# A change to a kernel

A Trainium2 kernel in Tile. Each change is traced through the code before it is run; then its result is given, and at the end why.

## The inputs

From the reference program:

~~~python
D_MODEL = 1024
BATCH = 1
SEQ = 128
DEPTH = 1
DEC_BATCH = 1
DEC_SEQ = 512
PAST_LEN = 128
GRID_W = 64
ML_HEADS = 4
ML_DIM = 1024
ML_HEAD_DIM = ML_DIM // ML_HEADS
SC_DIM = 1024
CONV_W = 3
D_FF = 2816
CHUNK = 128
N_MOD = 9
N_DIR = 2
EPS = 1e-6
Q_OFF = 0
K_OFF = Q_OFF + ML_DIM
V_OFF = K_OFF + ML_DIM
O_OFF = V_OFF + ML_DIM
IG_OFF = O_OFF + ML_DIM
FG_OFF = IG_OFF + N_DIR * ML_HEADS
B_OFF = FG_OFF + N_DIR * ML_HEADS
C_OFF = B_OFF + SC_DIM
X_OFF = C_OFF + SC_DIM
GML_OFF = X_OFF + SC_DIM
GSC_OFF = GML_OFF + D_MODEL
IN_COLS = GSC_OFF + D_MODEL
kernel_name = "hybrid_mlstm_shortconv_diffusion_step"
_drawn_inputs = setup_inputs
def setup_inputs(seed: int = 0) -> dict:
    key = jax.random.key(seed)
    ks = jax.random.split(key, 24)
    f32 = jnp.float32
    D = D_MODEL
    def nrm(k, shape, s):
        return jax.random.normal(k, shape, f32) * s
    fbias = jnp.tile(jnp.linspace(3.0, 6.0, ML_HEADS, dtype=f32), N_DIR)
    return {
        'x_prompt': nrm(ks[0], (BATCH, SEQ, D), 1.0),
        'x_sample': nrm(ks[1], (DEC_BATCH, DEC_SEQ, D), 1.0),
        'state_C': nrm(ks[2], (DEC_BATCH, DEPTH, N_DIR, ML_HEADS, ML_HEAD_DIM, ML_HEAD_DIM), 0.5),
        'state_n': nrm(ks[3], (DEC_BATCH, DEPTH, N_DIR, ML_HEADS, ML_HEAD_DIM), 0.5),
        'state_m': nrm(ks[4], (DEC_BATCH, DEPTH, N_DIR, ML_HEADS), 1.0),
        'c': nrm(ks[5], (DEC_BATCH, D), 1.0),
        'c_ctx': nrm(ks[6], (D,), 1.0),
        'w_mod': nrm(ks[7], (DEPTH, D, N_MOD * D), 0.5 * D ** -0.5),
        'b_mod': nrm(ks[8], (DEPTH, N_MOD * D), 0.02),
        'norm_g': 1.0 + nrm(ks[9], (DEPTH, 3, D), 0.02),
        'ffn1_w1': nrm(ks[10], (DEPTH, D, 2 * D_FF), D ** -0.5),
        'ffn1_w2': nrm(ks[11], (DEPTH, D_FF, D), D_FF ** -0.5),
        'w_in': nrm(ks[12], (DEPTH, D, IN_COLS), D ** -0.5),
        'b_in': nrm(ks[13], (DEPTH, IN_COLS), 0.02).at[:, FG_OFF:B_OFF].add(fbias),
        'conv_w': nrm(ks[14], (DEPTH, CONV_W, SC_DIM), CONV_W ** -0.5),
        'conv_b': nrm(ks[15], (DEPTH, SC_DIM), 0.02),
        'ml_norm': 1.0 + nrm(ks[16], (DEPTH, ML_DIM), 0.02),
        'w_ml_out': nrm(ks[17], (DEPTH, ML_DIM, D), ML_DIM ** -0.5),
        'w_sc_out': nrm(ks[18], (DEPTH, SC_DIM, D), SC_DIM ** -0.5),
        'w_o': nrm(ks[19], (DEPTH, D, D), D ** -0.5),
        'ffn2_w1': nrm(ks[20], (DEPTH, D, 2 * D_FF), D ** -0.5),
        'ffn2_w2': nrm(ks[21], (DEPTH, D_FF, D), D_FF ** -0.5),
        'final_norm': 1.0 + nrm(ks[22], (D,), 0.02),
    }
def setup_inputs(seed=0):
    import zlib
    import numpy as np
    out = dict(_drawn_inputs(seed))
    spreads = {}
    factors = {'state_n': 5.871, 'state_m': 3.057, 'conv_b': 8.0, 'ml_norm': 8.0, 'final_norm': 2.824}
    for name, (base, spread) in spreads.items():
        noise = np.random.default_rng([zlib.crc32(name.encode()), seed]).standard_normal(out[name].shape)
        drawn = base * np.exp(spread * noise) if base else spread * noise
        out[name] = __import__('jax').numpy.asarray(drawn.astype(out[name].dtype))
    for name, factor in factors.items():
        out[name] = (out[name] * factor).astype(out[name].dtype)
    return out
~~~

## The kernel

This version passes the check below. Parts that the changes do not touch are left out, as marked.

~~~python
from contextlib import ExitStack
import concourse.bass as bass
import concourse.tile as tile
from concourse import mybir
from concourse._compat import with_exitstack
F32 = mybir.dt.float32
F32R = mybir.dt.float32r
AF = mybir.ActivationFunctionType
OP = mybir.AluOpType
P = 128
D = 1024
KT = 8
# ... lines 13 to 15 left out
NCH = T // P
DFF = 2816
NFF = DFF // P
NH = 4
# ... lines 20 to 35 left out
def mixer_step(ctx: ExitStack, tc: tile.TileContext, x_prompt, x_sample, state_C, state_n, state_m,
# ... lines 37 to 40 left out
    V, A, G, PE = nc.vector, nc.scalar, nc.gpsimd, nc.tensor
    pool = lambda name, **kw: tc.tile_pool(name=name, bufs=1, **kw)
    cst = ctx.enter_context(pool("cst"))
    ring = ctx.enter_context(pool("ring"))
# ... lines 45 to 71 left out
            rtile[n] = ring.tile([P, 1024], F32, name="wr", bufs=RAWB)
# ... lines 73 to 112 left out
    def run(prog):
        for el in prog:
# ... lines 115 to 122 left out
            for o in el["ops"]:
                o = dict(o, base=base, raws=[base + r for r in o["raws"]])
                mine.append(o)
# ... lines 126 to 132 left out
        for el in prog:
# ... lines 134 to 151 left out
    def weave(main, extra):
        n, m = len(main), len(extra)
        e = 0
        out = []
        for i, el in enumerate(main):
            el = dict(el, fill=[])
            out.append(el)
            while e < m and e * n < (i + 1) * m:
                if extra[e]["raws"] or out[-1] is not el:
                    out.append(extra[e])
                else:
                    el["fill"].append(extra[e])
                e += 1
        return out + extra[e:]
# ... lines 166 to 210 left out
    def pair_steps(order, ev, spare_v):
# ... lines 212 to 216 left out
        for name in order:
# ... lines 218 to 235 left out
            elif name == "S3":
                prod(name, S["c"], False)
                S["c22"] = t3()
                if spare_v:
# ... lines 240 to 247 left out
            else:
                prod(name, S["c"], False)
                late.append(lambda: ev(1, 0, S["c"][:, :HT]))
                late.append(lambda: ev(1, 1, S["c22"]))
            yield
    def pair_el(load1, load2, ev, e1=None, spare_v=False):
        po = pair_ops(e1=e1)
        def emit():
            nf = len(fill)
            for i, _ in enumerate(pair_steps(ORDER, ev, spare_v)):
                relax(7 - i)
                drain(nf - nf * (i + 1) // 7)
        return dict(element([load1, load2], [po[name] for name in ORDER], emit), pair=True)
    def tile_ops(nk, t=0):
        out = []
        for k0 in range(0, nk, 4):
            n = min(4, nk - k0) * P
            out.append({"raws": [0], "n": n,
# ... lines 266 to 278 left out
    def head_el(blocks, chain, work, mid=()):
# ... lines 280 to 283 left out
        def emit():
# ... lines 285 to 303 left out
            for k in range(KT):
                if k == 4:
                    for t in range(3):
                        w[t].append(op())
# ... lines 308 to 340 left out
    def halves_el(loads, nk, acts, ev, after):
        per = (nk + 3) // 4
        def emit():
# ... lines 344 to 347 left out
            for m in range(len(loads)):
                w = [op() for _ in range(per)]
                ws.append(w)
# ... lines 351 to 397 left out
    G.iota(jp, pattern=[[1, P]], base=0, channel_multiplier=-1)
# ... lines 399 to 414 left out
    at = 0
# ... lines 416 to 509 left out
    def mod_mid(ch, half):
        us, fs = mod_half(ch, half)
        els = []
        for i, (load, emit) in enumerate(us):
            def go(w, emit=emit, last=(i == 3)):
                emit(w)
                if last:
                    soon.append(fs[0])
                    lazy.extend(fs[1:])
            els.append(dict(element([load], [], go), calm=True))
        return els
    def mod_dve(ch, halves, wide):
        units = []
        for half in halves:
            hold_ = {}
            for kq in range(4):
                fns = []
                for i in range(2):
                    for k in range(2):
# ... lines 529 to 539 left out
                        fns.append(fn)
# ... lines 541 to 553 left out
                units.append((mod_load(ch, half, kq), fns, [red, fin] if kq == 3 else []))
        return units
    def with_units(main, units, spare=0):
# ... lines 557 to 560 left out
        for i, el in enumerate(main):
            el = dict(el, raws=list(el["raws"]), fill=list(el.get("fill", ())))
            now, post = post[:1], post[1:]
            while e < m and e * n < (i + 1) * m:
                load, fns, more = units[e]
                at_ = len(el["raws"])
                el["raws"].append(load)
                for j, fn in enumerate(fns):
# ... lines 569 to 573 left out
                    el["fill"].append(step(go))
# ... lines 575 to 577 left out
            out.append(el)
# ... lines 579 to 636 left out
    def diags(pieces):
        out = []
        for rc, c0, c1, dst in pieces:
            dg = tp.tile([P, P], F32, name="dg", bufs=6)
            V.tensor_scalar(dg[:, :c1 - c0], ident[:, c0:c1], rc, None, op0=OP.mult)
            out.append((dg, c1 - c0, dst))
# ... lines 643 to 717 left out
    def add_x(m, h, ps, g, last):
# ... lines 719 to 723 left out
        if last:
            SQ.append(lambda: square(m, h))
# ... lines 726 to 731 left out
    def ffn(w1, w2, g, lists, head_of, e1=None):
        head, els, f0 = [], [], 0
        for size in GROUPS:
            U = {}
            grp = []
            for j in range(size):
                sa = {}
                def ev(mi, h, src, sa=sa, j=j, U=U):
# ... lines 740 to 742 left out
                    else:
# ... lines 744 to 748 left out
                        lazy.append(put_u)
# ... lines 750 to 752 left out
                else:
                    grp.append(pair_el(*p, e1 if f0 == 0 else None))
# ... lines 755 to 760 left out
            if last:
                w2s.append(halves_el([ld(m) for m in range(2, KT)], size, acts,
                                     lambda m, h, ps: add_x(m + 2, h, ps, g, True), lists))
            els.append((grp, w2s))
# ... lines 765 to 823 left out
    def first_head(blocks):
# ... lines 825 to 841 left out
        def emit():
# ... lines 843 to 866 left out
            w[2].append(op())
# ... lines 868 to 871 left out
            def uncap():
                ptr["cap"] = 1 << 20
                for t in range(2):
                    w[t].append(op())
# ... lines 876 to 938 left out
    prog = [step(early_up), step(consts_in)] + [step(first(ch)) for ch in range(NCH)]
    prog += [step(first_rows), uel[0], step(consts_in2), step(rows_fn(0)), step(rows_fn(1))]
    sc_ = [step(first_scale(h, k)) for h, k in [(h, k) for h in (0, 1) for k in range(4)] +
           [(h, k) for h in (0, 1) for k in range(4, 8)]]
    prog += sc_[:3] + uel[1:2] + [step(early_low)] + sc_[3:6] + uel[2:3] + sc_[6:8] + uel[3:4] + fsc[:1] + sc_[8:10]
    prog += uel[4:5] + fsc[1:] + sc_[10:12] + uel[5:6] + sc_[12:14] + uel[6:7] + sc_[14:16] + uel[7:8] + fsh
    prog += [step(gain(0, SC1, 0, 4))]
    ptr["cap"] = 0
    head, els = ffn(ffn1_w1, ffn1_w2, G1, after_lists(1, SHM), first_head)
    prog += [head] + with_units(els[0][0], mod_units(G1)) + [step(lambda: relax(0)), step(half_gate(G1))]
# ... lines 949 to 953 left out
    prog.append(step(open_ma))
# ... lines 955 to 958 left out
    prog += with_units(main + w2s[:-1], mod_dve(SHM, (0, 1), ma_wide) + mod_dve(SCM, (0, 1), ma_wide) +
                   mod_dve(SH2, (0,), ma_wide), 2)
    prog += [step(gain(1, SCM)), step(lambda: PO["ma_x"].close()), w2s[-1]]
# ... lines 962 to 997 left out
    def open_h1():
        PO["h1"] = mx.enter_context(pool("h1"))
# ... lines 1000 to 1124 left out
    HD = [dict() for _ in range(NH)]
    def q_pair(h, nm_, off):
        S = HD[h]
        def ev(mi, hf, src):
            col0 = off + h * DH + mi * P
            if hf == 0 or (nm_, mi) not in S:
                if nm_ in "qk":
                    S[nm_, mi] = xp.tile([P, T], F32, name="x", bufs=KT)
                else:
                    S[nm_, mi] = PO["h1"].tile([P, T], F32, name=nm_, bufs=2)
# ... lines 1135 to 1144 left out
    def w_load_(h, ch):
        def f():
            w = HD[h]["w", ch] = PO["h1"].tile([P, 2, P], F32, name="wt", bufs=5)
# ... lines 1148 to 1157 left out
    def head_steps(h):
        S = HD[h]
        els = []
        add = lambda *fs: els.append(step(lambda: [f() for f in fs]))
# ... lines 1162 to 1252 left out
        def rs_begin():
            x = S["ss"]
            w = S["rs"] = PO["mlp"].tile([P, 2, NCH], F32, name="hrs")
# ... lines 1256 to 1259 left out
        def rs_iter():
            x, y, t = S["ss"], S["rs"][:, 0], S["rs"][:, 1]
# ... lines 1262 to 1264 left out
        def hnorm():
            for ch in range(NCH):
                V.tensor_scalar(S["hs"][:, ch, :], S["hs"][:, ch, :], S["rs"][:, 0, ch:ch + 1], None, op0=OP.mult)
# ... lines 1268 to 1279 left out
        none = lambda: None
        S["tail"] = [rs_iter, lambda: (rs_iter(), rs_iter()), hnorm, none, r_out(0), r_out(1)]
        out = HD[h - 1]["tail"] if h else [none] * 6
        add(begin, v_tok(0), out[0])
        add(w_add(h, 2), v_tok(1), w_load_(h, 4), out[1])
        add(w_exp(h, 0), out[2])
        add(w_exp(h, 1), w_add(h, 3), scores(0))
        add(w_exp(h, 2), w_add(h, 4), scores(1), v_tok(2))
        add(w_exp(h, 3), out[4], scores(2), k_tok(0, 0, 1))
        add(w_exp(h, 4), out[5], v_tok(3), scores(3))
        add(v_tok(4), hs_in, scores(4))
        add(num(0, 0), upd(0, 0), k_tok(1, 0))
        add(num(0, 1), sq_(0), upd(0, 1), k_tok(4, 1))
        add(num(1, 0), upd(1, 0))
        add(num(4, 1), upd(4, 1), k_tok(2, 0))
        add(num(2, 0), upd(2, 0), k_tok(3, 1))
        add(num(3, 1), upd(3, 1), k_tok(3, 0))
        add(num(3, 0), sq_(3), upd(3, 0), k_tok(2, 1))
        add(num(2, 1), sq_(2), upd(2, 1))
        add(num(4, 0), sq_(4))
        add(num(1, 1), sq_(1))
        add(rs_begin)
        if h + 1 == NH:
            add(S["tail"].pop(0))
            add(S["tail"].pop(0))
        if h + 1 < NH:
            for ch in range(4):
                els[13 + ch] = both(els[13 + ch], w_load_(h + 1, ch))
            for ch in range(2):
                els[16 + ch] = both(els[16 + ch], w_add(h + 1, ch))
        return els
    def both(el, f):
        return step(lambda: (el["emit"](), f()))
    def open_ml():
        PO["rw"].close()
        mp = PO["mlp"] = mx.enter_context(pool("mlp"))
        PO["vt"] = mp.tile([P, NCH, DH + 1], F32, name="vt")
        G.memset(PO["vt"][:, :, DH:], 1.0)
    def close_ml():
        mx.close()
    gd = dr.tile([KT, P, T], F32, name="gd")
    def gml_pair(m):
        def ev(mi, h, src):
            t = t3()
            A.activation(t, src, AF.Tanh, scale=0.5, bias=halves[:, HG, m + mi:m + mi + 1])
            G.dma_start(gd[m + mi][:, hsl(h)], t)
        return z_load(GML_OFF + m * P), z_load(GML_OFF + (m + 1) * P), ev
    CV = {}
    def cx_pair(m):
        def ev(mi, h, src):
            if mi == 0:
                CV["c", h] = t = t3()
                A.activation(t, src, AF.Identity, bias=bias(C_OFF + m * P))
                return
            u = CV["c", h]
            V.scalar_tensor_tensor(u, src, bias(X_OFF + m * P), u, op0=OP.add, op1=OP.mult)
            if h == 0:
                CV[m] = xp.tile([P, T], F32, name="x", bufs=KT)
            uc = CV[m][:, hsl(h)]
            w0, w2 = col("cw", m), col("cw", 2 * KT + m)
            def mid():
                A.activation(uc, u, AF.Identity, scale=col("cw", KT + m), bias=col("cb", m))
            def side(o, i, lo, hi, w):
                def f():
                    a, b = (o[:, :, 1:], i[:, :, :-1]) if lo else (o[:, :, :-1], i[:, :, 1:])
                    V.scalar_tensor_tensor(a, b, w, a, op0=OP.mult, op1=OP.add)
                return f
            segs = [(uc, u)] if h else [(uc[:, P:], u[:, P:])]
            segs = [(a.rearrange("p (r w) -> p r w", w=GW), b.rearrange("p (r w) -> p r w", w=GW))
                    for a, b in segs]
            if h == 0:
                segs.append((uc[:, None, :P], u[:, None, :P]))
            lazy.insert(h, mid)
            for o, i in segs:
                lazy.extend([side(o, i, True, False, w0), side(o, i, False, True, w2)])
        return z_load(C_OFF + m * P), z_load(X_OFF + m * P), ev
    h0 = head_q(0)
    chain, work = right_chain(1, SHM)
    prog.append(head_el([(gate_load, gate_ev)] + blocks_of(h0[0]) + blocks_of(h0[1]), chain, work,
                        mod_mid(GM, 0)))
# ... lines 1360 to 1371 stand in the diff
            jobs = [cx_pair(0), o_pair, cx_pair(1)]
        prog += weave([pair_el(*j) for j in jobs], head_steps(h))
    def n_out():
        p = aux()
        PE.transpose(p[:16, :P], nout, ident)
        t = tp.tile([16, P], F32, name="nrow")
        V.tensor_copy(t, p[:16, :P])
        G.dma_start(dap(new_n, 0, [[P, 16], [1, P]]), t)
    m2 = ExitStack()
    def open_m2():
        close_ml()
        PO["b"] = m2.enter_context(pool("b"))
    RB, PB, YB = {}, {}, {}
    def bpair():
        return (PO["b"].tile([P, HT], F32R, name="Bh", bufs=16), PO["b"].tile([P, HT], F32R, name="Bl", bufs=16))
    RT = {}
    def r_load(j):
        def f():
            RT[j] = xp.tile([P, T], F32, name="x", bufs=KT)
            G.dma_start(RT[j], rd[j])
        return f
    def r_in(j):
        def f():
            for h in range(2):
                hi, lo = RB[j, h] = bpair()
                raw_, g = RT[j][:, hsl(h)], halves[:, HM, j:j + 1]
                A.activation(hi, raw_, AF.Copy, scale=g)
                V.scalar_tensor_tensor(lo, raw_, g, f32(hi), op0=OP.mult, op1=OP.subtract)
        return f
    GM_T = {}
    def g_load(m):
        def f():
            GM_T[m] = xp.tile([P, T], F32, name="x", bufs=KT)
            G.dma_start(GM_T[m], gd[m])
        return f
    def ml_ev(m):
        def ev(h, ps):
            t = GM_T[m][:, hsl(h)]
            V.scalar_tensor_tensor(t, t, 1.0, ps, op0=OP.add, op1=OP.mult)
            if h == 1:
                G.dma_start(td[m], GM_T[m])
        return ev
    def bg_pair(m):
        def ev(mi, h, src):
            uc = CV[m + mi][:, hsl(h)]
            V.scalar_tensor_tensor(uc, src, bias(B_OFF + (m + mi) * P), uc, op0=OP.add, op1=OP.mult)
            def put_b():
                PB[m + mi, h] = bpair()
                split(uc, *PB[m + mi, h])
            lazy.append(put_b)
        return z_load(B_OFF + m * P), z_load(B_OFF + (m + 1) * P), ev
    GS = [None] * KT
    def gsc_pair(m):
        def ev(mi, h, src):
            if h == 0:
                GS[m + mi] = xp.tile([P, T], F32, name="x", bufs=KT)
            A.activation(GS[m + mi][:, hsl(h)], src, AF.Sigmoid, bias=bias(GSC_OFF + (m + mi) * P))
        return z_load(GSC_OFF + m * P), z_load(GSC_OFF + (m + 1) * P), ev
    TL = {}
    def t_in(m):
        def f():
            for h in range(2):
                TL[m, h] = t = t3()
                G.dma_start(t, td[m][:, hsl(h)])
        return f
    YO = (("11", "21"), ("T3", "T4"))
    def sc_ev(m):
        def ev(h, ps):
            g = GS[m][:, hsl(h)]
            t = TL[m, h]
            V.tensor_mul(g, ps, g)
            V.scalar_tensor_tensor(t, t, 0.5, g, op0=OP.mult, op1=OP.add)
            if h == 0:
                return
            for i in range(2):
                YB[m, i] = hpair(YO[i][m // 4])
                split(TL[m, i], *YB[m, i])
            if m:
                x_in(m - 1)
        return ev
    def x_in(m):
        X[m] = xp.tile([P, T], F32, name="x", bufs=KT)
        G.dma_start(X[m], xd[m])
    def m_wide():
        return [xp.tile([P, T], F32, name="x", bufs=KT)[:, :512]]
    def h_wide():
        return [hpool(o).tile([P, HT], F32, name="H" + o + "h", bufs=4)[:, :256] for o in ("T1", "T2")]
    def open_u2():
        m2.close()
        open_u()
    rs = list(HD[NH - 1]["tail"])
    for j in range(3):
        rs[j] = (lambda f, j: lambda: (f(), r_load(j)()))(rs[j], j)
# ... lines 1465 to 1471 stand in the diff
    prog.append(step(g_load(0)))
    prog += with_units(ml, mod_dve(GM, (1,), m_wide) + mod_dve(SH2, (1,), m_wide))
# ... lines 1474 to 1480 stand in the diff
    for m in range(KT - 1):
        sc[m]["fill"] = [step(t_in(m + 1))]
    wo = [plain_el(w_load(w_o, 0, KT, m * P, D), KT, y_acts, lambda h, ps, m=m: add_x(m, h, ps, GM, True))
          for m in range(5)]
    wo[0] = dict(wo[0], first=[lambda: x_in(KT - 1), open_u2])
    prog += with_units(sc + wo, mod_dve(SC2, (0, 1), h_wide) + mod_dve(G2, (1,), h_wide), 1)
    prog += [step(gain(2, SC2))]
    prog.append(halves_el([w_load(w_o, 0, KT, m * P, D) for m in range(5, KT)], KT, y_acts,
                          lambda m, h, ps: add_x(m + 5, h, ps, GM, True), after_lists(2, SH2)))
    FN, YT = [], {}
    def fn_in():
        for q in range(4):
            t = hpool(OPS_H[q]).tile([P, HT], F32, name="H" + OPS_H[q] + "h", bufs=4)
            G.dma_start(t[:, :256], dap(final_norm, q * 256, [[0, P], [1, 256]]))
            FN.append(t)
    def y_part(m, h):
        def f():
            p = aux()
            for i, a in enumerate(PIECES[h]):
                PE.transpose(p[:, i * P:(i + 1) * P], X[m][:, a:a + P], ident)
            q = m // 2
            for i in range(3):
                if h:
                    if m == 0:
                        YT[1, i] = ring.tile([P, 1024], F32, name="wr", bufs=RAWB)
                    V.tensor_mul(YT[1, i][:, m * P:(m + 1) * P], p[:, i * P:(i + 1) * P],
                                 FN[q][:, (m % 2) * P:(m % 2 + 1) * P])
                    continue
                if m % 2 == 0:
                    YT[h, i, q] = hpool(OPS_H[q]).tile([P, HT], F32,
                                                       name="H" + OPS_H[q] + "h", bufs=4)
                V.tensor_mul(YT[h, i, q][:, (m % 2) * P:(m % 2 + 1) * P], p[:, i * P:(i + 1) * P],
                             FN[q][:, (m % 2) * P:(m % 2 + 1) * P])
        return f
    def y_out():
        r = stats(0)
        for i, a in enumerate(PIECES[0]):
            for q in range(4):
                t = YT[0, i, q]
                if q % 2:
                    A.activation(t[:, :256], t[:, :256], AF.Copy, scale=r[:, i:i + 1])
                else:
                    V.tensor_scalar(t[:, :256], t[:, :256], r[:, i:i + 1], None, op0=OP.mult)
        for i, a in enumerate(PIECES[0]):
            p0 = 64 if i == 2 else 0
            for q in range(4):
                dst = dap(y_prompt, q * 256, [[D, P], [1, 256]]) if a == 0 else \
                    dap(y_sample, (a + p0 - P) * D + q * 256, [[D, P - p0], [1, 256]])
                nc.sync.dma_start(dst, YT[0, i, q][p0:, :256])
    def y_last():
        r = stats(1)
        for i in (0, 2, 1):
            t, a, n = YT[1, i], PIECES[1][i], 64 if i == 1 else P
            V.tensor_scalar(t[:, 384:], t[:, 384:], r[:, i:i + 1], None, op0=OP.mult)
            A.activation(t[:, :384], t[:, :384], AF.Copy, scale=r[:, i:i + 1])
            nc.sync.dma_start(dap(y_sample, (a - P) * D, [[D, n], [1, D]]), t[:n, :])
    YQ = []
    def y_after(h, i):
        while len(YQ) > 1:
            YQ.pop(0)()
    def y_rest():
        stats_first()
        while YQ:
            YQ.pop(0)()
    def y_queue(m, h):
        YQ.append(y_part(m, h))
        if m == KT - 1 and h == 0:
            YQ.append(y_out)
    PO["y"] = y_queue
    head, els = ffn(ffn2_w1, ffn2_w2, G2, y_after, lambda bl: head_el(bl, *right_chain(2, SH2), mod_mid(G2, 0)))
    prog += [head] + els[0][0] + [step(half_gate(G2))]
    for i in range(3):
        prog += els[i][1] + els[i + 1][0]
    prog += [step(fn_in), step(lambda: PO.update(yon=True))] + els[3][1]
    prog += [step(y_rest), step(y_last)]
    run(prog)
    PO["u_x"].close()
_INS = ['x_prompt', 'x_sample', 'state_C', 'state_n', 'state_m', 'c', 'c_ctx', 'w_mod', 'b_mod',
        'norm_g', 'ffn1_w1', 'ffn1_w2', 'w_in', 'b_in', 'conv_w', 'conv_b', 'ml_norm', 'w_ml_out',
        'w_sc_out', 'w_o', 'ffn2_w1', 'ffn2_w2', 'final_norm']
_OUTS = [(1, 128, 1024), (1, 512, 1024), (1, 1, 2, 4, 256, 256), (1, 1, 2, 4, 256), (1, 1, 2, 4)]
def kernel(**inputs):
# ... lines 1563 to 1567 left out
    for name in _INS:
        a = np.ascontiguousarray(inputs[name])
        arrays[f"in_{name}_dram"] = a
        args.append(nc.dram_tensor(f"in_{name}_dram", a.shape, mybir.dt.from_np(a.dtype),
                                   kind="ExternalInput").ap())
    for i, shape in enumerate(_OUTS):
        args.append(nc.dram_tensor(f"out_{i}_dram", shape, F32, kind="ExternalOutput").ap())
# ... lines 1575 to 1578 left out
~~~

## The check

Each version is built for the chip and then run in the instruction-level simulator with its race detector on. The run must end, and the outputs must be finite and agree with the reference within bounds. A version can fail by a data race, a semaphore race, a deadlock, NaN or inf, wrong values, a read of memory that it has not written, or a refusal by the build. The simulator fills memory that was never written with NaN and refuses most reads of bytes that still belong to an earlier tile. Tile gives a tile its slot at its first write; tiles of one tag take their slots in the order in which the code first writes them, while other ready work may be reordered; a deadlock over slots is found when the kernel is built.

## Change 1, to the kernel above

~~~diff
--- before.py
+++ after.py
@@ -1360,12 +1360,12 @@
     prog += [step(spill_x), step(close_u), step(halve), step(open_h1)]
     gate, NG = gates(), 38
     h1 = head_q(1)
-    prog += weave([pair_el(*j, spare_v=True) for j in (h0[2], gml_pair(0), h1[0], h1[1])],
+    prog += weave([pair_el(*j, spare_v=True) for j in (h0[2], gml_pair(0), gml_pair(2), h1[0], h1[1])],
                   [step(lambda: next(gate, None))] * NG + [step(open_ml)])
     for h in range(NH):
         o_pair = q_pair(h, "o", O_OFF)
         if h == 0:
-            jobs = [gml_pair(2), h1[2], o_pair]
+            jobs = [gml_pair(4), h1[2], o_pair]
         elif h + 1 < NH:
             jobs = head_q(h + 1) + [o_pair]
         else:
@@ -1465,7 +1465,7 @@
     rs += [n_out, lambda: None, open_m2]
     rs += [lambda j=j: (r_in(j)(), r_load(j + 3)() if j + 3 < KT else None) for j in range(KT)]
     rs = [step(f) for f in rs]
-    prog += weave([pair_el(*gml_pair(m), spare_v=True) for m in (4, 6)], rs)
+    prog += weave([pair_el(*j, spare_v=True) for j in (gml_pair(6), bg_pair(0))], rs)
     ml = [plain_el(w_load(w_ml_out, 0, KT, m * P, D), KT, lambda k, h: RB[k, h], ml_ev(m)) for m in range(KT)]
     for m in range(KT):
         ml[m]["fill"] = [step(g_load(m + 1))] if m + 1 < KT else []
@@ -1474,7 +1474,7 @@
     for m in range(0, KT, 2):
         if m:
             prog += [pair_el(*cx_pair(m), G), pair_el(*cx_pair(m + 1), G)]
-        prog.append(pair_el(*bg_pair(m), G, spare_v=True))
+            prog.append(pair_el(*bg_pair(m), G, spare_v=True))
     prog += weave([pair_el(*gsc_pair(m)) for m in range(0, KT, 2)], [step(lambda: None)] * 3 + [step(t_in(0))])
     y_acts = lambda k, h: YB[k, h]
     sc = [plain_el(w_load(w_sc_out, 0, KT, m * P, D), KT, lambda k, h: PB[k, h], sc_ev(m)) for m in range(KT)]
~~~

### Trace

1. Hunks in order.
 - First weave: `gml_pair(2)` joins, making five pairs. It uses `t3()` tiles, `halves` and DRAM `gd[2]`, `gd[3]`.
 - Head 0 jobs: `gml_pair(4)` replaces `gml_pair(2)`.
 - The weave with `rs`: pairs become `gml_pair(6)` and `bg_pair(0)`. This touches `CV[0]`, `CV[1]` (tag "x"), `PB[0..1, h]` in `PO["b"]`, tags "Bh" and "Bl" with `bufs=16`.
 - Loop over m: `bg_pair(m)` moves under `if m`, so it runs for 2, 4 and 6.

2. Does every `gd` row still get written before `g_load`? The pairs are 0 and 2 in the first weave, 4 at head 0, 6 beside `rs`, which gives rows 0 to 7. `step(g_load(0))` follows the last of them. Covered.

3. Does `open_ml` move past its place? There are 39 extras over n=5. At i=4 the condition `e * 5 < 5 * 39` admits e up to 38, so `open_ml` is still in the last pair's fill (`h1[1]`), before `head_steps(0)`. The 38 gate steps all precede it. Unchanged in effect.

4. Is `PO["b"]` open when `bg_pair(0)` asks for it? `S["tail"]` has 6 entries. The last head pops two, leaving 4. So `rs` has 4 + 3 + 8 = 15 steps, with `open_m2` at index 6 and `r_in(j)` at 7+j. In `weave`, n=2 and m=15: at i=0 `e * 2 < 15` admits e = 0..7, and at i=1 the rest. The fill of `gml_pair(6)` is therefore the tail, `n_out`, a blank, `open_m2` and `r_in(0)`. The fill of `bg_pair(0)` is `r_in(1)` to `r_in(7)`. The last call of the first pair is `drain(0)`, so the pool is open.

5. Are `CV[0]` and `CV[1]` complete when read? `cx_pair(0)` and `cx_pair(1)` run in the last head. The latter's late evs and up to 8 lazy entries fall into `gml_pair(6)`, where `relax(7 - i)` descends to 1. One side operation on `CV[1]` may remain, ahead of any `put_b` in `lazy`. Its reader, ev(1, ·), is in `late`, after the pair's final product. The bodies of `relax`, `drain` and the late runner are left out. No failure is shown here.

6. How many "Bh" tiles are live? `r_in(j)` makes two per j: 16 `RB` tiles, filling all 16 slots. Each `ml` element reads `RB[k, h]` for every k, and m runs to 7, so no `RB` tile is released before the m=7 element has read it. Before the change, `bg_pair(0)` was emitted after `ml`, so `PB` reused freed slots. Now four `PB` tiles are requested beside the sixteen: 20 against 16, and "Bl" alike.

7. Would that merely delay `PB`? If all 16 `RB` tiles are first written before any `PB`, and the `PB` writes are emitted after `ml`, they can wait for `ml` to finish. The emission order decides it.

8. Run `bg_pair(0)` by hand: nf=7 and `drain(nf - nf * (i + 1) // 7)` leaves 6, 5, ..., 0, one `r_in` per step. After i=0 it is `r_in(1)`; after i=3, `r_in(4)`; after i=6, `r_in(7)`. Within each step `relax(7 - i)` comes before `drain`. Only ev(1, ·) is seen in `late`, at the final step, so ev(0,0) and ev(0,1) come by then and append two `put_b` entries. Taking `relax(n)` as emptying `lazy` down to n entries, as `relax(0)` before `half_gate` suggests, `relax(1)` at i=6 must run at least `put_b` for `PB[0,0]`, with or without the leftover side of step 5.

9. So the order of first writes in "Bh" is: `RB[0..6]`, 14 tiles; `PB[0,0]`, the 15th; `RB[7,0]`, the 16th; `RB[7,1]`, the 17th. The 17th needs a release. `PB[0,0]` is released only after the `sc` matmuls, and an `RB` tile only after `ml` m=7. The first `ml` element already needs `RB[7,1]`, and `sc` itself needs the `td` result of `ml` through `t_in`. This is a closed cycle. An earlier `put_b` would only make it worse.

10. Remaining places. In the last hunk, `PB[0..1]` and `CV` for m = 2, 4, 6 are all produced under their names before `sc`. Tag "x" loses two long-lived tiles earlier if anything. `bg_pair(0)` keeps its ev on the Vector engine, which may read PSUM.

11. Weighing: the one fault is slot exhaustion in "Bh"/"Bl", certain once a `PB` first write precedes `RB[7,1]`; the unseen `relax` is the only reservation. The cycle would be found while building, ahead of any value. The forecast is a deadlock.

Verdict before the run: it deadlocks (chance of passing: 10 in 100).

### Result

The version deadlocked.

~~~text
DeadlockException: Deadlock detected!
Tile Bh_10893 (needed by I-10895, InstActivation from kernel.py::1398) is waiting for a slot of tag 'Bh' (without tag= or offset=, a tile's tag is its name) of pool 'b' (bufs=16); all of that tag's slots are held by Bh_10679, Bh_10683, Bh_10716, Bh_10720, Bh_10747, Bh_10751, Bh_10777, Bh_10781, Bh_10804, Bh_10808, Bh_10835, Bh_10839, Bh_10861, Bh_10865, Bh_10869, Bh_10889.
Tile wr_10981 (needed by I-10982, InstDMACopy from kernel.py::458) is waiting for a slot of tag 'wr' (without tag= or offset=, a tile's tag is its name) of pool 'ring' (bufs=5); all of that tag's slots are held by wr_10523, wr_10731, wr_10761, wr_10818, wr_10979.
If the tiles on a line above must be live at the same time, raise bufs= for their tag or give some of them another tag.
  line 1575, in kernel: with tile.TileContext(nc) as tc:
~~~

## Trying a fix

Step 9 found this. The waiting `Bh_10893` at line 1398, in `r_in`, fits `RB[7,1]`; the 16 holders fit its `RB` tiles and `PB[0,0]`. The `wr` line is likely a consequence. The split of `bg_pair(0)` must wait until after `ml`.

~~~diff
--- before.py
+++ after.py
@@ -1382,5 +1382,5 @@
         close_ml()
         PO["b"] = m2.enter_context(pool("b"))
-    RB, PB, YB = {}, {}, {}
+    RB, PB, YB, held_puts = {}, {}, {}, []
     def bpair():
         return (PO["b"].tile([P, HT], F32R, name="Bh", bufs=16), PO["b"].tile([P, HT], F32R, name="Bl", bufs=16))
@@ -1419,5 +1419,5 @@
                 PB[m + mi, h] = bpair()
                 split(uc, *PB[m + mi, h])
-            lazy.append(put_b)
+            (lazy if m else held_puts).append(put_b)
         return z_load(B_OFF + m * P), z_load(B_OFF + (m + 1) * P), ev
     GS = [None] * KT
@@ -1464,5 +1464,5 @@
         rs[j] = (lambda f, j: lambda: (f(), r_load(j)()))(rs[j], j)
     rs += [n_out, lambda: None, open_m2]
-    rs += [lambda j=j: (r_in(j)(), r_load(j + 3)() if j + 3 < KT else None) for j in range(KT)]
+    rs += [lambda j=j: (relax(0), r_in(j)(), r_load(j + 3)() if j + 3 < KT else None) for j in range(KT)]
     rs = [step(f) for f in rs]
     prog += weave([pair_el(*j, spare_v=True) for j in (gml_pair(6), bg_pair(0))], rs)
@@ -1472,4 +1472,5 @@
     prog.append(step(g_load(0)))
     prog += with_units(ml, mod_dve(GM, (1,), m_wide) + mod_dve(SH2, (1,), m_wide))
+    prog.append(step(lambda: lazy.extend(held_puts)))
     for m in range(0, KT, 2):
         if m:
~~~

All 16 `RB` tiles now come first; the four held splits enter `lazy` after `ml`, so `PB` reuses released slots. Without those entries, if the unseen `relax(1)` leaves one entry, a side operation on `CV[1]` could outlast it and follow the multiplication; `relax(0)` in the `r_in` steps should prevent that. The unseen `relax` and late runner are the main risk. `CV[0]` and `CV[1]` occupy tag "x" during `ml`, as before change 1, so its count should not grow. Chance of passing: 82 in 100.

The patched version passed the check.

The run confirms that the patched version as a whole passes the check; it was not run on a chip. The patch cures the fault. It holds the four splits of `bg_pair(0)` back until `ml` has been emitted, while the products of that pair stay beside `rs`. "must wait until after `ml`" is too strong: more `bufs` or a tag of its own for `PB` would do, space allowing. `relax(0)` rests on left-out lines, and no run tested it alone.

## Why change 1 failed

A tile waits until a slot of its tag is free, as the message shows, so a cycle closes once the slots are full and every tile in them can be released only after a later first write of the same tag. Before the change `bg_pair(0)` came after `ml`: all of `RB` had its slots before `PB` asked, and `ml` freed them without needing `PB`.

On a chip. The build stops while the instructions are being ordered, so no program exists and nothing reaches a chip.

The trace in hindsight. The forecast was right. Steps 6 and 9 decided it: 16 slots that `RB` alone would fill, and a `PB` tile written before the last `RB` tile.

Step 9's "`RB[0..6]`, 14 tiles; `PB[0,0]`, the 15th" is likely false. One `bpair` and its two instructions take four ids (`Bh_10893`, used by I-10895). `Bh_10861` is followed at once by `Bh_10865` and `Bh_10869`, then `Bh_10889` and `Bh_10893`. That fits `PB[0,0]` 13th, just before `RB[6]` and one step before the `relax(1)` of step 8, since the last product would stand between `RB[6]` and a split in the last step; the message names no pair. The 17th is `RB[7,1]` if only one `PB` tile came before it, and `RB[7,0]` if `Bh_10889` is `PB[0,1]`; the message does not tell which, so the try's reading of `RB[7,1]` is one of two.

Step 8 rested on the unseen `relax`, and its placing of that split at i=6 is then likely false too. The message bears out only that a `PB` write preceded the last `RB` write: the waiting tile is one of the 16 of `RB`, so at least one of the 16 holders is not. The other counts hold: 15 `rs` steps, seven fills, four `PB` tiles.

To carry over. When a producer is moved ahead of the consumer that frees a tag's slots, add its tiles to those already live under that tag. If the total exceeds `bufs`, check whether any tile in the slots can be released without the write that is left waiting.
